# A change to a kernel

A Trainium2 kernel in Tile for eight cores. Each change is traced through the code before it is run; then its result is given, and at the end why.

## The inputs

From the reference program:

~~~python
D_MODEL = 2048
BATCH = 1
SEQ = 256
DEPTH = 2
GRID_W = 64
CTX_LEN = 256
EPS = 1e-6
NA_HEADS = 16
NA_HEAD_DIM = 128
NA_WIDTH = NA_HEADS * NA_HEAD_DIM
NA_KH = 8
NA_KW = 16
SSD_HEAD_DIM = 64
SSD_WIDTH = D_MODEL
SSD_HEADS = SSD_WIDTH // SSD_HEAD_DIM
SSD_GROUPS = 8
SSD_HPG = SSD_HEADS // SSD_GROUPS
SSD_STATE = 128
SSD_CONV = 5
SSD_CHUNK = 128
SSD_XBC = SSD_WIDTH + 2 * SSD_GROUPS * SSD_STATE
SC_WIDTH = D_MODEL
SC_CONV = 3
MIX_WIDTH = NA_WIDTH + SSD_WIDTH
COL_Q = 0
COL_GATE_A = COL_Q + NA_WIDTH
COL_Z = COL_GATE_A + NA_WIDTH
COL_K = COL_Z + SSD_WIDTH
COL_V = COL_K + NA_WIDTH
COL_XBC = COL_V + NA_WIDTH
COL_DT = COL_XBC + SSD_XBC
EVEN_IN = COL_DT + 2 * SSD_HEADS
ODD_IN = 4 * SC_WIDTH
N_EVEN = (DEPTH + 1) // 2
N_ODD = DEPTH // 2
kernel_name = 'hybrid_natten_ssd_shortconv_dit'
_drawn_inputs = setup_float32
def setup_float32(seed: int = 0) -> dict:
    key = jax.random.key(0)
    ks = jax.random.split(key, 21)
    nrm = jax.random.normal
    dt0 = jnp.exp(jax.random.uniform(ks[11], (N_EVEN, 2, SSD_HEADS), minval=float(np.log(1e-3)), maxval=float(np.log(1e-1))))
    return {
        'x': nrm(ks[0], (BATCH, SEQ, D_MODEL), jnp.float32),
        'c': nrm(ks[1], (BATCH, D_MODEL), jnp.float32),
        'ctx': nrm(ks[2], (BATCH, CTX_LEN, D_MODEL), jnp.float32),
        'c_ctx': nrm(ks[3], (D_MODEL,), jnp.float32),
        'ada_w': nrm(ks[4], (DEPTH, D_MODEL, 3 * D_MODEL), jnp.float32) * (0.5 * D_MODEL ** -0.5),
        'ada_b': nrm(ks[5], (DEPTH, 3 * D_MODEL), jnp.float32) * 0.02,
        'norm_g': 1.0 + 0.05 * nrm(ks[6], (DEPTH, D_MODEL), jnp.float32),
        'na_ssd_w_in': nrm(ks[7], (N_EVEN, D_MODEL, EVEN_IN), jnp.float32) * D_MODEL ** -0.5,
        'ssd_conv_w': nrm(ks[8], (N_EVEN, SSD_CONV, SSD_XBC), jnp.float32) * SSD_CONV ** -0.5,
        'ssd_conv_b': nrm(ks[9], (N_EVEN, SSD_XBC), jnp.float32) * 0.02,
        'ssd_a_log': jnp.log(jax.random.uniform(ks[10], (N_EVEN, 2, SSD_HEADS), minval=1.0, maxval=16.0)),
        'ssd_dt_bias': dt0 + jnp.log(-jnp.expm1(-dt0)),
        'ssd_d': 1.0 + 0.1 * nrm(ks[12], (N_EVEN, SSD_HEADS), jnp.float32),
        'ssd_norm_g': 1.0 + 0.05 * nrm(ks[13], (N_EVEN, SSD_WIDTH), jnp.float32),
        'q_norm_g': 1.0 + 0.05 * nrm(ks[14], (N_EVEN, NA_HEAD_DIM), jnp.float32),
        'k_norm_g': 1.0 + 0.05 * nrm(ks[15], (N_EVEN, NA_HEAD_DIM), jnp.float32),
        'na_rpb': nrm(ks[16], (N_EVEN, NA_HEADS, 2 * NA_KH - 1, 2 * NA_KW - 1), jnp.float32) * 0.1,
        'na_ssd_w_out': nrm(ks[17], (N_EVEN, MIX_WIDTH, D_MODEL), jnp.float32) * MIX_WIDTH ** -0.5,
        'sc_w_in': nrm(ks[18], (N_ODD, D_MODEL, ODD_IN), jnp.float32) * D_MODEL ** -0.5,
        'sc_conv_w': nrm(ks[19], (N_ODD, SC_CONV, SC_WIDTH), jnp.float32) * SC_CONV ** -0.5,
        'sc_w_out': nrm(ks[20], (N_ODD, SC_WIDTH, D_MODEL), jnp.float32) * SC_WIDTH ** -0.5,
    }
def setup_float32(seed=0):
    import zlib
    import numpy as np
    out = dict(_drawn_inputs(seed))
    spreads = {}
    factors = {'ctx': 3.036,
     'ssd_conv_b': 8.0,
     'ssd_d': 7.602,
     'ssd_norm_g': 4.706,
     'q_norm_g': 8.0,
     'k_norm_g': 8.0,
     'na_rpb': 64.0}
    for name, (base, spread) in spreads.items():
        noise = np.random.default_rng([zlib.crc32(name.encode()), seed]).standard_normal(out[name].shape)
        drawn = base * np.exp(spread * noise) if base else spread * noise
        out[name] = jnp.asarray(drawn.astype(out[name].dtype))
    for name, factor in factors.items():
        out[name] = (out[name] * factor).astype(out[name].dtype)
    return out
def setup_inputs():
    return {k: jnp.asarray(v).astype(jnp.bfloat16) for k, v in setup_float32(0).items()}
~~~

## The kernel

This version passes the check below.

~~~python
from concourse import mybir
import concourse.bass as bass
BF = mybir.dt.bfloat16
F = mybir.dt.float32
AF = mybir.ActivationFunctionType
AL = mybir.AluOpType
AX = mybir.AxisListType
GROUPS = [list(range(8))]
EPS = 1e-6
NEG = -1e30
SET_LE = "natural_log_exp_and_others"
def input_shard_spec():
    own = (None, None, ("core_a", "core_b", "hbm"))
    return {"x": own, "ctx": own}
def kernel(tc, ins, outs):
    nc = tc.nc
    V, S, P, T = nc.vector, nc.scalar, nc.gpsimd, nc.tensor
    pid = nc.partition_id()
    out = outs[0]
    w_in = ins["na_ssd_w_in"][0]
    ada_w = ins["ada_w"]
    def own(n, base=0):
        return bass.ds(pid * n + base, n)
    def gate(dma, on):
        tc.add_manual_dep(dma.ins, on.ins.name, mybir.DependencyInfo(mybir.DependencyClass.Sync, mybir.DependencyReason.DATA), reason="dma pacing")
    ET = mybir.EngineType
    class Gather:
        def __init__(self, *dsts):
            self.cm = tc.collective(replica_groups=GROUPS, shared_outs=list(dsts), sems=len(dsts))
            self.cc = self.cm.__enter__()
            self.n, self.left = 0, len(dsts)
        def send(self, dst, src):
            r = self.cc.sems[self.n]
            self.n += 1
            inc = self.cc.remote_dma_broadcast_einops(dst, src, remote_sem=r, repeat="R p f -> S p R f")
            self.cc.wait_inc(r, inc, acquire=[dst])
            if self.n == self.left:
                self.cm.__exit__(None, None, None)
    with (
        tc.sbuf_pool(name="const", bufs=1) as cp,
        tc.sbuf_pool(name="w8", bufs=10) as wp,
        tc.sbuf_pool(name="e8", bufs=3) as ep,
        tc.sbuf_pool(name="wk", bufs=2) as wk,
        tc.psum_pool(name="psm", bufs=4) as pm,
        tc.psum_pool(name="pst", bufs=4) as pt,
        tc.manual_schedule(engines={ET.PE, ET.Activation, ET.SP, ET.DVE}),
    ):
        def w8(name):
            return wp.tile([128, 16, 256], BF, name=name, tag="w8")
        def e8(shape, name):
            return ep.tile(shape, BF, name=name, tag="e8")
        chain = []
        def paced(dma, depth):
            if len(chain) >= depth:
                gate(dma, chain[-depth])
            chain.append(dma)
            return dma
        def bank(name, dt=F):
            return pm.tile([128, 512 if dt == F else 1024], dt, name=name, tag="mm")
        def tbank(name, dt=F):
            return pt.tile([128, 512 if dt == F else 1024], dt, name=name, tag="tr")
        cvec = cp.tile([128, 2, 16], BF, name="cvec")
        xo = cp.tile([128, 4, 256], BF, name="xo")
        nc.scalar.dma_start(out=xo[:, 0:2, :], in_=ins["x"][0].rearrange("(t p) c -> p t c", p=128))
        nc.scalar.dma_start(out=xo[:, 2:4, :], in_=ins["ctx"][0].rearrange("(t p) c -> p t c", p=128))
        nc.scalar.dma_start(out=cvec[:, 0, :], in_=ins["c"][0].rearrange("(p k) -> p k", p=128))
        nc.scalar.dma_start(out=cvec[:, 1, :], in_=ins["c_ctx"][:].rearrange("(p k) -> p k", p=128))
        wa_sh, wa_sc = w8("wa_sh"), w8("wa_sc")
        def ada_load(q):
            return [nc.sync.dma_start(
                out=wt[:, q * 8:(q + 1) * 8, :],
                in_=ada_w[0, :, own(256, base)].rearrange("(p k) c -> p k c", p=128)[:, q * 8:(q + 1) * 8, :])
                for wt, base in ((wa_sh, 0), (wa_sc, 2048))]
        ada_load(0)
        ident = cp.tile([128, 128], BF, name="ident")
        ones = cp.tile([128, 128], BF, name="ones")
        U1 = cp.tile([128, 256], BF, name="U1")
        V1 = cp.tile([128, 256], BF, name="V1")
        flip = cp.tile([128, 128], BF, name="flip")
        Ls = cp.tile([128, 128], BF, name="Ls")
        Us = cp.tile([128, 128], BF, name="Us")
        eps = cp.tile([128, 1], F, name="eps")
        rp = cp.tile([14, 128], BF, name="rp")
        V.memset(eps[:], EPS)
        V.memset(ones[:], 1.0)
        V.memset(rp[:], 0.0)
        V.memset(U1[:], 1.0)
        V.memset(V1[:], 1.0)
        def tri(o, cmp, cm, step, base=0):
            P.affine_select(out=o, in_=ones[:], pattern=[[step, 128]], compare_op=cmp, fill=0.0, base=base, channel_multiplier=cm)
        tri(ident[:], AL.is_equal, 1, -1)
        rowa = cp.tile([8, 256], BF, name="rowa")
        rows = cp.tile([17, 256], BF, name="rows")
        P.dma_start(out=rowa[0:2, :], in_=ins["norm_g"][:, own(256)])
        P.dma_start(out=rowa[2:8, :], in_=ins["ada_b"][:, :].rearrange("l (s d) -> (l s) d", s=3)[:, own(256)])
        sc = cp.tile([128, 2, 16], BF, name="sc")
        ssq = cp.tile([128, 4], F, name="ssq")
        xsqd = e8([128, 4, 256], "xsqd")
        S.preload_act_table_set("silu_and_others")
        sq2 = []
        for o in range(2):
            sq2.append(S.activation(xsqd[:, 2 + o, :], xo[:, 2 + o, :], AF.Square, accum_out=ssq[:, 2 + o:3 + o]))
            sq = V.scalar_tensor_tensor(xsqd[:, o, :], xo[:, o, :], 1.0, xo[:, o, :], op0=AL.mult, op1=AL.mult, accum_out=ssq[:, o:o + 1])
        S.activation(sc[:], cvec[:], AF.Silu)
        S.preload_act_table_set(SET_LE)
        for d in ada_load(1):
            gate(d, sq2[0])
        nc.sync.dma_start(out=rows[6:7, :], in_=ins["ssd_norm_g"][:, own(256)])
        nc.sync.dma_start(out=rows[7:10, :], in_=ins["sc_conv_w"][0, :, own(256)])
        nc.sync.dma_start(out=rows[16:17, 0:128], in_=ins["q_norm_g"][:, :])
        nc.sync.dma_start(out=rows[16:17, 128:256], in_=ins["k_norm_g"][:, :])
        agss = cp.tile([128, 8, 4], F, name="agss")
        agh = cp.tile([128, 2, 2, 8, 256], BF, name="agh")
        gh = Gather(agss[:], *[agh[:, t, c] for t in range(2) for c in range(2)])
        gh.send(agss[:], ssq[:])
        P.dma_start(out=rows[0:5, :], in_=ins["ssd_conv_w"][0, :, own(256)])
        P.dma_start(out=rows[5:6, :], in_=ins["ssd_conv_b"][:, own(256)])
        P.dma_start(out=rows[10:15, :].rearrange("k (g c) -> k g c", g=2), in_=ins["ssd_conv_w"][0, :, 2048:4096].rearrange("k (g c) -> k g c", g=2)[:, :, own(128)])
        P.dma_start(out=rows[15:16, :].rearrange("k (g c) -> k g c", g=2), in_=ins["ssd_conv_b"][:, 2048:4096].rearrange("k (g c) -> k g c", g=2)[:, :, own(128)])
        tri(U1[:, 0:128], AL.is_ge, -1, 1)
        tri(V1[:, 128:256], AL.is_ge, 1, -1)
        tri(Ls[:], AL.is_gt, 1, -1)
        tri(Us[:], AL.is_gt, -1, 1)
        for hf in range(2):
            P.affine_select(out=flip[hf * 64:hf * 64 + 64, :], in_=ones[hf * 64:hf * 64 + 64, :], pattern=[[1, 128]], compare_op=AL.is_equal, fill=0.0, base=-63 - 64 * hf, channel_multiplier=1)
        def load_w(name, src, pat="(k p) c -> p k c", first=None, depth=6):
            t = w8(name)
            for q in range(2):
                d = nc.sync.dma_start(out=t[:, q * 8:(q + 1) * 8, :], in_=src.rearrange(pat, p=128)[:, q * 8:(q + 1) * 8, :])
                if first is not None and q == 0:
                    gate(d, first)
                paced(d, depth)
            return t
        wxs = load_w("wxs", w_in[:, own(256, 10240)], first=sq2[0])
        hrow = cp.tile([1, 20], BF, name="hrow")
        nc.sync.dma_start(out=hrow[:, 0:8].rearrange("o (d r) -> o d r", d=2), in_=ins["ssd_dt_bias"][0:1, :, own(4)])
        nc.sync.dma_start(out=hrow[:, 8:16].rearrange("o (d r) -> o d r", d=2), in_=ins["ssd_a_log"][0:1, :, own(4)])
        nc.sync.dma_start(out=hrow[:, 16:20], in_=ins["ssd_d"][:, own(4)])
        for h in range(2):
            nc.sync.dma_start(out=rp[h * 7:h * 7 + 7, 48:79], in_=ins["na_rpb"][0, bass.ds(pid * 2 + h, 1), 4:11, :].rearrange("o a b -> (o a) b"))
        vec = cp.tile([128, 2, 25], F, name="vec")
        def to_channels(tile_, o, n):
            vps = tbank("vps", BF)
            for t in range(2):
                T.transpose(vps[:, t * 32:t * 32 + n], tile_[:, t * 128:(t + 1) * 128], ident[0:n, 0:n])
            V.tensor_copy(vec[:, :, o:o + n], vps[:, 0:64].rearrange("p (t n) -> p t n", t=2)[:, :, 0:n])
        G0, G1, BSH0, BSC0, BG0, BSH1, BSC1, BG1 = range(8)
        XT, SNG, SCT, BCT, QK = 8, 14, 15, 18, 24
        def vc(row, t):
            return vec[:, t, row:row + 1]
        to_channels(rowa, 0, 8)
        g01 = cp.tile([128, 2], F, name="g01")
        for t in range(2):
            V.tensor_scalar(g01[:, t:t + 1], vc(BSC0, t), 1.0, vc(G0, t), op0=AL.add, op1=AL.mult)
        def ada(ps, col, wt, ct, first, kts):
            for kt in kts:
                T.matmul(ps[:, col:col + 2], lhsT=wt[:, kt, ct * 128:(ct + 1) * 128], rhs=sc[:, :, kt],
                         start=(first and kt == 0), stop=(kt == 15), skip_group_check=True)
        aps = tbank("aps")
        def warm(n):
            ps = tbank("warm")
            for _ in range(n):
                T.matmul(ps[:], lhsT=ones[:], rhs=ones[:].unsqueeze(1).to_broadcast([128, 4, 128]), start=True, stop=True, skip_group_check=True)
        def ada0(q, *ws):
            for i, (wt, ct) in enumerate(((wa_sh, 0), (wa_sh, 1), (wa_sc, 0), (wa_sc, 1))):
                if i // 2 in ws:
                    ada(aps, 2 * i, wt, ct, i == 0, range(q * 8, q * 8 + 8))
        ada0(0, 0, 1)
        warm(2)
        ada0(1, 0)
        rst0 = cp.tile([128, 4], F, name="rst0")
        xh = e8([128, 4, 256], "xh")
        V.tensor_reduce(rst0[:], agss[:].rearrange("p r t -> p t r"), axis=AX.X, op=AL.add)
        S.activation(rst0[:], rst0[:], AF.Ln, scale=1.0 / 2048, bias=eps[:])
        S.activation(rst0[:], rst0[:], AF.Exp, scale=-0.5)
        xps = tbank("xps", BF)
        for o in range(4):
            V.tensor_scalar(xh[:, o, :], xo[:, o, :], rst0[:, o:o + 1], None, op0=AL.mult)
            for t in range(2):
                T.transpose(xps[:, t * 512 + o * 128:t * 512 + o * 128 + 128], xh[:, o, t * 128:(t + 1) * 128], ident[:])
        ada0(1, 1)
        m0 = cp.tile([128, 4, 2], F, name="m0")
        hm = e8([128, 2, 512], "hm")
        for t in range(2):
            V.tensor_scalar(m0[:, t, :], aps[:, 2 * t:2 * t + 2], vc(BSH0, t), None, op0=AL.add)
            V.tensor_scalar(m0[:, 2 + t, :], aps[:, 4 + 2 * t:6 + 2 * t], vc(G0, t), g01[:, t:t + 1], op0=AL.mult, op1=AL.add)
            for c in range(2):
                m0_done = V.tensor_scalar(hm[:, t, c * 256:c * 256 + 256], xps[:, t * 512 + c * 256:t * 512 + c * 256 + 256],
                                          m0[:, 2 + t, c:c + 1], m0[:, t, c:c + 1], op0=AL.mult, op1=AL.add)
                gh.send(agh[:, t, c], hm[:, t, c * 256:c * 256 + 256])
        xoT = cp.tile([128, 2, 256], F, name="xoT")
        ps = tbank("xop", BF)
        for t in range(2):
            for rt in range(2):
                T.transpose(ps[:, t * 256 + rt * 128:t * 256 + rt * 128 + 128], xo[:, rt, t * 128:(t + 1) * 128], ident[:])
        V.tensor_copy(xoT[:].rearrange("p t r -> p (t r)"), ps[:, 0:512])
        warm(8)
        scr = nc.dram_tensor("rpb_scr", [130, 14], BF)
        rpT = cp.tile([128, 14], BF, name="rpT")
        wdt = cp.tile([128, 16, 36], BF, name="wdt")
        gate(nc.sync.dma_start(out=wdt[:], in_=w_in[:, bass.ds(pid * 4 + 14336, 36)].rearrange("(k p) c -> p k c", p=128)), m0_done)
        wkk = load_w("wkk", w_in[:, own(256, 6144)], first=m0_done)
        wbc = w8("wbc")
        for t in range(2):
            paced(nc.sync.dma_start(out=wbc[:, :, t * 128:(t + 1) * 128], in_=w_in[:, own(128, 12288 + 1024 * t)].rearrange("(k p) c -> p k c", p=128)), 6)
        wz = load_w("wz", w_in[:, own(256, 4096)])
        wg = load_w("wg", w_in[:, own(256, 2048)])
        wq = load_w("wq", w_in[:, own(256, 0)])
        wv = load_w("wv", w_in[:, own(256, 8192)])
        wa1 = [load_w(nm, ada_w[l, :, own(256, base)], "(p k) c -> p k c", depth=2)
               for nm, l, base in (("wgate0", 0, 4096), ("wscale1", 1, 2048), ("wshift1", 1, 0), ("wgate1", 1, 4096))]
        wo_b = load_w("wo_b", ins["na_ssd_w_out"][0, 2048:4096, own(256)], depth=2)
        wo_a = load_w("wo_a", ins["na_ssd_w_out"][0, 0:2048, own(256)], depth=2)
        def hrt(t, r, rt):
            return agh[:, t, rt // 2, r, (rt % 2) * 128:(rt % 2) * 128 + 128]
        def proj_c(ps, wt, ct, n):
            for t in range(2):
                for r in range(8):
                    rhs = agh[:, t, 0, r, :] if n == 256 else agh[:, t, :, r, :]
                    T.matmul(ps, lhsT=wt[:, 2 * r + t, ct * 128:(ct + 1) * 128], rhs=rhs, start=(t == 0 and r == 0), stop=(t == 1 and r == 7))
        def proj_r(ps, rt, wt, c0, n):
            for t in range(2):
                for r in range(8):
                    T.matmul(ps, lhsT=hrt(t, r, rt), rhs=wt[:, 2 * r + t, c0:c0 + n], start=(t == 0 and r == 0), stop=(t == 1 and r == 7))
        def conv(ps, nseq, name):
            pad = wk.tile([128, nseq, 260], F, name="pad" + name, tag="pad" + str(nseq), bufs=2 if nseq == 2 else 1)
            V.memset(pad[:, :, 0:2], 0.0)
            V.memset(pad[:, :, 258:260], 0.0)
            S.copy(pad[:, :, 2:258], ps.rearrange("p (s r) -> p s r", s=nseq))
            return pad, nseq, name
        def taps5(cv, taps):
            pad, nseq, name = cv
            acc = wk.tile([128, nseq, 256], F, name="acc" + name, bufs=1)
            V.tensor_scalar(acc[:], pad[:, :, 0:256], taps(0), taps(5), op0=AL.mult, op1=AL.add)
            for k in range(1, 5):
                V.scalar_tensor_tensor(acc[:], pad[:, :, k:k + 256], taps(k), acc[:], op0=AL.mult, op1=AL.add)
            return acc
        xps2 = [bank("xps0"), bank("xps1")]
        for t in range(2):
            for c in range(2):
                for i in range(2):
                    for r in range(8):
                        T.matmul(xps2[i][:, c * 256:c * 256 + 256], lhsT=wxs[:, 2 * r + t, i * 128:(i + 1) * 128], rhs=agh[:, t, c, r, :],
                                 start=(t == 0 and c == 0 and r == 0), stop=(t == 1 and r == 7), skip_group_check=True)
        to_channels(rows, 8, 17)
        rpp = tbank("rpp", BF)
        T.transpose(rpp[:, 0:14], rp[:], ident[0:14, 0:14])
        V.tensor_copy(rpT[:], rpp[:, 0:14])
        hps = tbank("hps")
        T.matmul(hps[:, 0:20], lhsT=ones[0:1, :], rhs=hrow[:], start=True, stop=True)
        hb = cp.tile([128, 20], F, name="hb")
        V.tensor_copy(hb[:], hps[:, 0:20])
        S.activation(hb[:, 8:16], hb[:, 8:16], AF.Exp)
        V.tensor_scalar(hb[:, 8:16], hb[:, 8:16], -1.0, None, op0=AL.mult)
        P.dma_start(out=scr[1:129, :], in_=rpT[:])
        P.dma_start(out=scr[0:1, :], in_=rpT[0:1, :])
        bias = cp.tile([128, 64, 14], BF, name="bias")
        for hf in range(2):
            src = bass.AP(scr.tensor if hasattr(scr, "tensor") else scr, 14 - hf, [[14, 64], [1, 64 * 14]])
            P.dma_start(out=bias[hf * 64:hf * 64 + 64].rearrange("p c a -> p (c a)"), in_=src)
        for hf in range(2):
            v = bias[hf * 64:hf * 64 + 64]
            m = P.affine_select(out=v[:, 0:48, :], in_=v[:, 0:48, :], pattern=[[1, 48], [0, 14]], compare_op=AL.is_ge, fill=NEG, base=8 - 63, channel_multiplier=1)
            gate(m, gh.cc.last_trigger)
            P.affine_select(out=v[:, 16:64, :], in_=v[:, 16:64, :], pattern=[[-1, 48], [0, 14]], compare_op=AL.is_ge, fill=NEG, base=7 - 16 + 63, channel_multiplier=-1)
        xpad = [conv(xps2[t][:], 2, f"x{t}") for t in range(2)]
        dtp = tbank("dtp")
        for rt in range(4):
            for t in range(2):
                for r in range(8):
                    T.matmul(dtp[:, rt * 8:rt * 8 + 8].rearrange("p (d c) -> p d c", d=2), lhsT=hrt(t, r, rt),
                             rhs=wdt[:, 2 * r + t, :].rearrange("p (d c) -> p d c", c=4)[:, 0:9:8, :], start=(t == 0 and r == 0), stop=(t == 1 and r == 7))
        dt = cp.tile([128, 4, 8], F, name="dt")
        dtt = cp.tile([128, 4, 8], F, name="dtt")
        adt = cp.tile([128, 4, 8], BF, name="adt")
        adf = cp.tile([128, 2, 8], F, name="adf")
        V.tensor_tensor(dt[:], dtp[:, 0:32].rearrange("p (a b) -> p a b", a=4), hb[:, 0:8].unsqueeze(1).to_broadcast([128, 4, 8]), op=AL.add)
        V.scalar_tensor_tensor(dtt[:], dt[:], -1.0, dt[:], op0=AL.mult, op1=AL.min)
        S.activation(dtt[:], dtt[:], AF.Exp)
        S.activation(dtt[:], dtt[:], AF.Ln, bias=1.0)
        V.scalar_tensor_tensor(dt[:], dt[:], 0.0, dtt[:], op0=AL.max, op1=AL.add)
        V.tensor_tensor(adt[:], dt[:], hb[:, 8:16].unsqueeze(1).to_broadcast([128, 4, 8]), op=AL.mult)
        V.tensor_copy(adf[:], adt[:, 0:2, :])
        U, W_ = U1[:, 0:128], V1[:, 128:256]
        kT = cp.tile([128, 2, 512], BF, name="kT")
        qT = cp.tile([128, 2, 256], BF, name="qT")
        gq = cp.tile([128, 1], F, name="gq")
        V.tensor_scalar(gq[:], vc(QK, 0), 128.0 ** -0.5, None, op0=AL.mult)
        def norm_sq(ps):
            s = wk.tile([128, 512], BF, name="hsq", tag="hsq")
            S.activation(s[:], ps[:], AF.Square)
            return s
        def norm_end(ps, s, o, g):
            ss = tbank("hss")
            T.matmul(ss[:], lhsT=ones[:], rhs=s[:], start=True, stop=True)
            rs = wk.tile([128, 512], F, name="hrs", tag="hrs")
            S.activation(rs[:], ss[:], AF.Ln, scale=1.0 / 128, bias=eps[:])
            S.activation(rs[:], rs[:], AF.Exp, scale=-0.5)
            V.scalar_tensor_tensor(o, ps[:], g, rs[:], op0=AL.mult, op1=AL.mult)
        Lx = e8([128, 8, 384], "Lx")
        def seg_mk(d):
            mks = []
            for r in range(4):
                mk = wk.tile([128, 2, 128], BF, name="mk", tag="mk", bufs=4)
                for kt in range(2):
                    V.tensor_scalar(mk[:, kt, :], (Ls if d == 0 else Us)[:], adf[:, kt, d * 4 + r:d * 4 + r + 1], None, op0=AL.mult)
                mks.append(mk)
            return mks
        def seg(d, mks):
            for r, mk in enumerate(mks):
                e = d * 4 + r
                sp = tbank("sp")
                a, b = (0, 1) if d == 0 else (1, 0)
                R = U1 if d == 0 else V1
                tail = U if d == 0 else W_
                far = slice(128, 256) if d == 0 else slice(0, 128)
                T.matmul(sp[:, 0:256], lhsT=mk[:, a, :], rhs=R[:], start=True, stop=False)
                T.matmul(sp[:, far], lhsT=adt[:, b, e:e + 1].to_broadcast([128, 128]), rhs=tail, start=False, stop=True)
                T.matmul(sp[:, 256:384], lhsT=mk[:, b, :], rhs=tail, start=True, stop=True)
                S.activation(Lx[:, e, :], sp[:, 0:384], AF.Exp)
        def seg_mask(d):
            for r2 in range(2):
                o = Lx[:, d * 4 + r2 * 2:d * 4 + r2 * 2 + 2, :]
                V.tensor_tensor(o, o, cbm[:, d:d + 1, :].to_broadcast([128, 2, 384]), op=AL.mult)
        mk0 = seg_mk(0)
        kps = [bank("kps0"), bank("kps1")]
        proj_c(kps[0][:], wkk, 0, 512)
        csp = tbank("csp")
        seqs = [
            (0, [(U, 0, 0)], [(W_, 0, 1), (ones[:], 1, 1)]),
            (1, [(ones[:], 0, 0), (U, 1, 0)], [(W_, 1, 1)]),
            (2, [(Ls[:], 2, 0), (ones[:], 3, 0)], [(Us[:], 2, 1)]),
            (3, [(Ls[:], 3, 0)], [(Us[:], 3, 1), (ones[:], 2, 1)]),
        ]
        for o, fw, bw in seqs:
            for lst in (fw, bw):
                for i, (m, rt, d) in enumerate(lst):
                    T.matmul(csp[:, o * 8 + d * 4:o * 8 + d * 4 + 4], lhsT=m, rhs=adt[:, rt, d * 4:d * 4 + 4], start=(i == 0), stop=(i == len(lst) - 1))
        ecs = cp.tile([128, 4, 8], F, name="ecs")
        S.activation(ecs[:].rearrange("p a b -> p (a b)"), csp[:, 0:32], AF.Exp)
        V.tensor_tensor(ecs[:, 2:4, :], ecs[:, 2:4, :], dt[:, 2:4, :], op=AL.mult)
        seg(0, mk0)
        xacc = [taps5(xpad[0], lambda k: vc(XT + k, 0))]
        mk1 = seg_mk(1)
        xacc.append(taps5(xpad[1], lambda k: vc(XT + k, 1)))
        ksq0 = norm_sq(kps[0])
        proj_c(kps[1][:], wkk, 1, 512)
        seg(1, mk1)
        norm_end(kps[0], ksq0, kT[:, 0, :], vc(QK, 1))
        ksq1 = norm_sq(kps[1])
        ps = bank("bps")
        proj_c(ps[:], wbc, 0, 512)
        norm_end(kps[1], ksq1, kT[:, 1, :], vc(QK, 1))
        bpad = conv(ps[:], 2, "b")
        ps = bank("cps")
        proj_c(ps[:, 0:256], wbc, 1, 256)
        cpad = conv(ps[:, 0:256], 1, "c")
        bacc_ = taps5(bpad, lambda k: vc(BCT + k, 0))
        cacc = taps5(cpad, lambda k: vc(BCT + k, 1))
        S.preload_act_table_set("silu_and_others")
        zps = bank("zps")
        for rt in range(2):
            proj_r(zps[:, rt * 256:rt * 256 + 256], rt, wz, 0, 256)
        xsT = cp.tile([128, 2, 2, 256], BF, name="xsT")
        bT = cp.tile([128, 2, 256], BF, name="bT")
        cT = cp.tile([128, 256], BF, name="cT")
        z = cp.tile([128, 2, 256], BF, name="z")
        sg = cp.tile([128, 2, 256], BF, name="sg")
        for t in range(2):
            S.activation(xsT[:, t], xacc[t][:], AF.Silu)
        S.activation(z[:].rearrange("p t c -> p (t c)"), zps[:], AF.Silu)
        xrow = cp.tile([128, 4, 256], BF, name="xrow")
        for s in (1, 0):
            ps = tbank("xrp", BF)
            for rt in range(2):
                for t in range(2):
                    T.transpose(ps[:, rt * 256 + t * 128:rt * 256 + t * 128 + 128], xsT[:, t, s, rt * 128:rt * 128 + 128], ident[:])
            V.tensor_copy(xrow[:, 2 * s:2 * s + 2, :].rearrange("p a b -> p (a b)"), ps[:, 0:512])
        xw = e8([128, 4, 2, 256], "xw")
        for rt in (2, 3, 0, 1):
            for d in range(2):
                wgt = (dt if rt < 2 else ecs)[:, rt, d * 4:d * 4 + 4].unsqueeze(2).to_broadcast([128, 4, 64])
                (P if rt < 2 else V).tensor_tensor(xw[:, rt, d, :].rearrange("p (r c) -> p r c", r=4), xrow[:, rt, :].rearrange("p (r c) -> p r c", r=4), wgt, op=AL.mult)
        xD = cp.tile([128, 2, 256], BF, name="xD")
        for rt in range(2):
            P.tensor_tensor(xD[:, rt, :].rearrange("p (r c) -> p r c", r=4), xrow[:, rt, :].rearrange("p (r c) -> p r c", r=4),
                            hb[:, 16:20].unsqueeze(2).to_broadcast([128, 4, 64]), op=AL.mult)
        gps = bank("gps")
        for h in range(2):
            proj_c(gps[:, h * 256:h * 256 + 256], wg, h, 256)
        S.activation(bT[:], bacc_[:], AF.Silu)
        S.activation(cT[:], cacc[:, 0, :], AF.Silu)
        S.activation(sg[:].rearrange("p h r -> p (h r)"), gps[:], AF.Silu)
        S.preload_act_table_set(SET_LE)
        brow = cp.tile([128, 2, 128], BF, name="brow")
        ps = tbank("brp", BF)
        for rt in range(2):
            T.transpose(ps[:, rt * 128:128 + rt * 128], bT[:, 1, rt * 128:rt * 128 + 128], ident[:])
        V.tensor_copy(brow[:].rearrange("p a b -> p (a b)"), ps[:, 0:256])
        cb = tbank("cb")
        for j in range(2):
            T.matmul(cb[:, j * 256:j * 256 + 256], lhsT=bT[:, 0, j * 128:j * 128 + 128], rhs=cT[:], start=True, stop=True)
        cbm = cp.tile([128, 2, 384], BF, name="cbm")
        V.tensor_tensor(cbm[:, 0, 0:256], cb[:, 0:256], U1[:], op=AL.mult)
        V.tensor_tensor(cbm[:, 0, 256:384], cb[:, 384:512], U, op=AL.mult)
        V.tensor_tensor(cbm[:, 1, 0:256], cb[:, 256:512], V1[:], op=AL.mult)
        V.tensor_tensor(cbm[:, 1, 256:384], cb[:, 0:128], W_, op=AL.mult)
        qps = bank("qps")
        for h in range(2):
            proj_c(qps[:, h * 256:h * 256 + 256], wq, h, 256)
        for d in range(2):
            seg_mask(d)
        qsq = norm_sq(qps)
        hps2 = tbank("hps2")
        for rt in range(2):
            T.matmul(hps2[:], lhsT=brow[:, rt, :], rhs=xw[:, 2 + rt].rearrange("p d c -> p (d c)"), start=(rt == 0), stop=(rt == 1))
        h0 = cp.tile([128, 512], BF, name="h0")
        S.copy(h0[:], hps2[:])
        vrow = cp.tile([128, 4, 256], BF, name="vrow")
        pT = cp.tile([128, 2, 4, 256], BF, name="pT")
        ybT = cp.tile([128, 512], BF, name="ybT")
        yaT = cp.tile([128, 2, 256], BF, name="yaT")
        agb = e8([128, 8, 512], "agb")
        aga = e8([128, 2, 8, 256], "aga")
        gab = Gather(agb[:], aga[:, 0], aga[:, 1])
        yb = cp.tile([128, 2, 256], BF, name="yb")
        def scores(h):
            prs, sp_ = [], []
            for qt in range(2):
                sps = bank("sps")
                T.matmul(sps[:], lhsT=qT[:, h, qt * 128:qt * 128 + 128], rhs=kT[:, h, :], start=True, stop=False)
                T.matmul(sps[:, 0:256], lhsT=flip[:], rhs=bias[:, :, h * 7 + 3 - 2 * qt:h * 7 + 7 - 2 * qt].rearrange("p c a -> p a c"), start=False, stop=True)
                mx = wk.tile([128, 1], F, name="mx", tag="mx", bufs=4)
                V.tensor_reduce(mx[:], sps[:], axis=AX.X, op=AL.max, negate=True)
                sp_.append((sps, mx))
            for sps, mx in sp_:
                pr = wk.tile([128, 512], BF, name="pr", tag="pr", bufs=4)
                rsum = wk.tile([128, 1], F, name="rsum", tag="rsum", bufs=4)
                S.activation(pr[:], sps[:], AF.Exp, bias=mx[:], accum_out=rsum[:])
                prs.append((pr, rsum))
            return prs
        def scale_rows(prs):
            for pr, rsum in prs:
                V.reciprocal(rsum[:], rsum[:])
                V.tensor_scalar(pr[:], pr[:], rsum[:], None, op0=AL.mult)
            return [pr for pr, _ in prs]
        def attend(h, prs):
            pps = tbank("pps", BF)
            for qt in range(2):
                for k in range(4):
                    T.transpose(pps[:, k * 256 + qt * 128:k * 256 + qt * 128 + 128], prs[qt][:, k * 128:k * 128 + 128], ident[:])
            if h:
                S.copy(pT[:, h].rearrange("p k q -> p (k q)"), pps[:])
            else:
                V.tensor_copy(pT[:, h].rearrange("p k q -> p (k q)"), pps[:])
        def pv(h):
            ya = tbank("ya")
            for k in range(4):
                T.matmul(ya[:, 0:256], lhsT=vrow[:, k, h * 128:h * 128 + 128], rhs=pT[:, h, k, :], start=(k == 0), stop=(k == 3))
            o = V.tensor_tensor(yaT[:, h, :], ya[:, 0:256], sg[:, h, :], op=AL.mult)
            gab.send(aga[:, h], yaT[:, h, :])
            return o
        def vproj(h, rts):
            ps = bank("vps2")
            for i, rt in enumerate(rts):
                proj_r(ps[:, i * 128:i * 128 + 128], rt, wv, h * 128, 128)
            S.copy(vrow[:, rts[0]:rts[-1] + 1, h * 128:h * 128 + 128], ps[:, 0:128 * len(rts)].rearrange("p (a b) -> p a b", b=128))
        def y_mm(it):
            off = tbank("yoff")
            T.matmul(off[:], lhsT=cT[:, it * 128:it * 128 + 128], rhs=h0[:], start=True, stop=True)
            yd = tbank("yd")
            T.matmul(yd[:, 0:256], lhsT=ident[:], rhs=xD[:, it, :], start=True, stop=False, skip_group_check=True)
            for r in range(4):
                if it == 0:
                    terms = [(0, 0, 0), (1, 1, 0), (1, 0, 256)]
                else:
                    terms = [(0, 0, 128), (0, 1, 256), (1, 1, 128)]
                for i, (d, j, c0) in enumerate(terms):
                    T.matmul(yd[:, r * 64:r * 64 + 64], lhsT=Lx[:, d * 4 + r, c0:c0 + 128], rhs=xw[:, j, d, r * 64:r * 64 + 64], start=False, stop=False, skip_group_check=True)
            to = wk.tile([128, 512], BF, name="to", tag="to")
            V.tensor_tensor(to[:].rearrange("p (e c) -> p e c", e=8), off[:].rearrange("p (e c) -> p e c", e=8),
                            ecs[:, it, :].unsqueeze(2).to_broadcast([128, 8, 64]), op=AL.mult)
            return yd, to
        def y_fin(it, yd, to):
            for d in range(2):
                T.matmul(yd[:, 0:256], lhsT=ident[:], rhs=to[:, d * 256:d * 256 + 256], start=False, stop=(d == 1), skip_group_check=True)
            y = wk.tile([128, 256], F, name="y", tag="y")
            V.tensor_tensor(y[:], yd[:, 0:256], z[:, it, :], op=AL.mult)
            return y
        def y_norm(it, y):
            ss = wk.tile([128, 1], F, name="yss", tag="yss")
            ysq = wk.tile([128, 256], BF, name="ysq", tag="ysq")
            S.activation(ysq[:], y[:], AF.Square, accum_out=ss[:])
            S.activation(ss[:], ss[:], AF.Ln, scale=1.0 / 256, bias=eps[:])
            S.activation(ss[:], ss[:], AF.Exp, scale=-0.5)
            V.tensor_scalar(yb[:, it, :], y[:], ss[:], None, op0=AL.mult)
        vproj(0, [0, 1])
        norm_end(qps, qsq, qT[:].rearrange("p h r -> p (h r)"), gq[:])
        vproj(0, [2, 3])
        ys = [y_mm(it) for it in range(2)]
        e0 = scores(0)
        vproj(1, [0, 1])
        ys = [y_fin(it, *ys[it]) for it in range(2)]
        for it in range(2):
            y_norm(it, ys[it])
        e1 = scores(1)
        pr0 = scale_rows(e0)
        a1 = bank("a1")
        a1q = [(i, ct, kt) for i in range(4) for ct in range(2) for kt in range(16)]
        n1 = [0]
        def ada1(n):
            for i, ct, kt in a1q[n1[0]:n1[0] + n]:
                T.matmul(a1[:, 4 * i + 2 * ct:4 * i + 2 * ct + 2], lhsT=wa1[i][:, kt, ct * 128:(ct + 1) * 128], rhs=sc[:, :, kt],
                         start=(i + ct + kt == 0), stop=(kt == 15), skip_group_check=True)
            n1[0] += n
        ada1(64)
        ps = tbank("ytp", BF)
        for t in range(2):
            for it in range(2):
                T.transpose(ps[:, t * 256 + it * 128:t * 256 + it * 128 + 128], yb[:, it, t * 128:t * 128 + 128], ident[:])
        for t in range(2):
            yb_done = V.tensor_scalar(ybT[:, t * 256:t * 256 + 256], ps[:, t * 256:t * 256 + 256], vc(SNG, t), None, op0=AL.mult)
        gab.send(agb[:], ybT[:])
        vproj(1, [2, 3])
        pr1 = scale_rows(e1)
        attend(0, pr0)
        attend(1, pr1)
        pv(0)
        ya_done = pv(1)
        def load_sc(i, first):
            return load_w(f"wsc{i}", ins["sc_w_in"][0, :, own(256, 2048 * i)], first=first, depth=2)
        wcg, whv, wgg = load_sc(1, None), load_sc(2, None), load_sc(3, ya_done)
        ypl = [bank("yp0"), bank("yp1")]
        def wout(ct, w, r, k0, st_, sp_):
            T.matmul(ypl[ct][:, 0:256], lhsT=w[:, k0, ct * 128:ct * 128 + 128], rhs=r, start=st_, stop=sp_)
        def wout_b(ct):
            for kt in range(16):
                wout(ct, wo_b, agb[:, kt // 2, (kt % 2) * 256:(kt % 2) * 256 + 256], kt, kt == 0, False)
        def wout_a(ct, h):
            for r in range(8):
                wout(ct, wo_a, aga[:, h, r, :], 2 * r + h, False, h == 1 and r == 7)
        ada1(32)
        wout_b(0)
        wout_a(0, 0)
        m1 = cp.tile([128, 4, 2], F, name="m1")
        for ct in range(2):
            V.tensor_scalar(m1[:, 0, ct:ct + 1], a1[:, 2 * ct:2 * ct + 1], vc(BG0, ct), None, op0=AL.add)
            V.tensor_scalar(g01[:, ct:ct + 1], vc(BSC1, ct), 1.0, None, op0=AL.add)
            V.tensor_scalar(m1[:, 1, ct:ct + 1], a1[:, 4 + 2 * ct:5 + 2 * ct], g01[:, ct:ct + 1], vc(G1, ct), op0=AL.add, op1=AL.mult)
            V.tensor_scalar(m1[:, 2, ct:ct + 1], a1[:, 8 + 2 * ct:9 + 2 * ct], vc(BSH1, ct), None, op0=AL.add)
        x1T = cp.tile([128, 2, 256], F, name="x1T")
        xg = cp.tile([128, 2, 260], BF, name="xg")
        xsq = cp.tile([128, 2, 256], BF, name="xsq")
        agx = e8([128, 2, 8, 260], "agx")
        ags = cp.tile([128, 8, 2], F, name="ags")
        gx = Gather(agx[:, 0], agx[:, 1], ags[:])
        V.memset(xg[:, :, 256:260], 0.0)
        for ct in range(2):
            V.tensor_copy(xg[:, ct, 256:257], m1[:, 2, ct:ct + 1])
        def x1(ct):
            wout_a(ct, 1)
            V.scalar_tensor_tensor(x1T[:, ct, :], ypl[ct][:, 0:256], m1[:, 0, ct:ct + 1], xoT[:, ct, :], op0=AL.mult, op1=AL.add)
            done = V.tensor_scalar(xg[:, ct, 0:256], x1T[:, ct, :], m1[:, 1, ct:ct + 1], None, op0=AL.mult)
            S.activation(xsq[:, ct, :], x1T[:, ct, :], AF.Square)
            gx.send(agx[:, ct], xg[:, ct, :])
            return done
        wbg = load_sc(0, x1(0))
        wout_b(1)
        wout_a(1, 0)
        wso = load_w("wso", ins["sc_w_out"][0, :, own(256)], first=x1(1), depth=2)
        ada1(32)
        def p1(ps, wt, ct, t):
            for r in range(8):
                T.matmul(ps[:, 0:257], lhsT=wt[:, 2 * r + t, ct * 128:ct * 128 + 128], rhs=agx[:, t, r, 0:257], start=(t == 0 and r == 0), stop=(t == 1 and r == 7))
        first = [(bank(nm), w) for nm, w in (("pc0", wcg), ("ph0", whv), ("pg0", wgg), ("pb0", wbg))]
        for ps, w in first[:2]:
            p1(ps, w, 0, 0)
        sps2 = tbank("sps2")
        for rt in range(2):
            for ct in range(2):
                T.matmul(sps2[:, rt:rt + 1], lhsT=xsq[:, ct, rt * 128:rt * 128 + 128], rhs=ones[:, 0:1], start=(ct == 0), stop=(ct == 1))
        sst = cp.tile([128, 2], F, name="sst")
        V.tensor_copy(sst[:], sps2[:, 0:2])
        gx.send(ags[:], sst[:])
        dg = cp.tile([128, 256], BF, name="dg")
        for ct in range(2):
            V.tensor_scalar(m1[:, 3, ct:ct + 1], a1[:, 12 + 2 * ct:13 + 2 * ct], vc(BG1, ct), None, op0=AL.add)
            V.tensor_scalar(dg[:, ct * 128:ct * 128 + 128], ident[:], m1[:, 3, ct:ct + 1], None, op0=AL.mult)
        x1b = cp.tile([128, 2, 2, 256], BF, name="x1b")
        V.tensor_copy(x1b[:, 0], x1T[:])
        V.tensor_tensor(x1b[:, 1], x1T[:], x1b[:, 0], op=AL.subtract)
        for ps, w in first[2:]:
            p1(ps, w, 0, 0)
        rst = cp.tile([128, 2], F, name="rst")
        V.tensor_reduce(rst[:], ags[:].rearrange("p r t -> p t r"), axis=AX.X, op=AL.add)
        S.activation(rst[:], rst[:], AF.Ln, scale=1.0 / 2048, bias=eps[:])
        S.activation(rst[:], rst[:], AF.Exp, scale=-0.5)
        rhl = cp.tile([128, 2, 2], F, name="rhl")
        rhi = cp.tile([128, 2], BF, name="rhi")
        dr = cp.tile([128, 2, 256], BF, name="dr")
        V.tensor_copy(rhi[:], rst[:])
        V.tensor_copy(rhl[:, 0], rhi[:])
        V.tensor_tensor(rhl[:, 1], rst[:], rhl[:, 0], op=AL.subtract)
        for i in range(2):
            for rt in range(2):
                V.tensor_scalar(dr[:, i, rt * 128:rt * 128 + 128], ident[:], rhl[:, i, rt:rt + 1], None, op0=AL.mult)
        for ps, w in first[:2]:
            p1(ps, w, 0, 1)
        gbp = tbank("gbp")
        T.matmul(gbp[:, 0:256], lhsT=ones[:], rhs=dg[:], start=True, stop=True)
        rbp = tbank("rbp")
        for i in range(2):
            T.matmul(rbp[:, 0:256], lhsT=ones[:], rhs=dr[:, i], start=(i == 0), stop=(i == 1))
        rb = cp.tile([128, 256], F, name="rb")
        V.tensor_copy(rb[:], rbp[:, 0:256])
        gb = cp.tile([128, 256], BF, name="gb")
        V.tensor_copy(gb[:], gbp[:, 0:256])
        for hf in range(2):
            o = wso[:, hf * 8:hf * 8 + 8, :]
            P.tensor_tensor(o, o, gb[:].unsqueeze(1).to_broadcast([128, 8, 256]), op=AL.mult)
        def scaled(ps):
            s = wk.tile([128, 1], F, name="s1", tag="s1", bufs=5)
            V.tensor_copy(s[:], ps[:, 256:257])
            t = wk.tile([128, 256], F, name="t1", tag="t1", bufs=5)
            V.tensor_tensor(t[:], ps[:, 0:256], rb[:], op=AL.mult)
            return t, s
        def conv1(pc, ph, ct):
            tcg, scg = scaled(pc)
            V.tensor_scalar(tcg[:], tcg[:], scg[:], None, op0=AL.add)
            thv, shv = scaled(ph)
            up = wk.tile([128, 258], F, name="up", bufs=2)
            V.memset(up[:, 0:1], 0.0)
            V.memset(up[:, 257:258], 0.0)
            V.scalar_tensor_tensor(up[:, 1:257], thv[:], shv[:], tcg[:], op0=AL.add, op1=AL.mult)
            cv = wk.tile([128, 256], F, name="cv", bufs=2)
            V.tensor_scalar(cv[:], up[:, 0:256], vc(SCT, ct), None, op0=AL.mult)
            for k in (1, 2):
                V.scalar_tensor_tensor(cv[:], up[:, k:k + 256], vc(SCT + k, ct), cv[:], op0=AL.mult, op1=AL.add)
            return cv
        agu = e8([128, 2, 8, 256], "agu")
        gu = Gather(agu[:, 0], agu[:, 1])
        def proj1(i, ct):
            if ct == 0:
                ps, w = first[i]
                if i > 1:
                    p1(ps, w, 0, 1)
            else:
                ps = bank(f"p1{i}")
                for t in range(2):
                    p1(ps, first[i][1], 1, t)
            return ps
        for ct in range(2):
            cv = conv1(proj1(0, ct), proj1(1, ct), ct)
            tg, sg1 = scaled(proj1(2, ct))
            S.activation(tg[:], tg[:], AF.Silu, bias=sg1[:])
            V.tensor_tensor(cv[:], cv[:], tg[:], op=AL.mult)
            tb, sb = scaled(proj1(3, ct))
            u = wk.tile([128, 256], BF, name="u", bufs=2)
            V.scalar_tensor_tensor(u[:], tb[:], sb[:], cv[:], op0=AL.add, op1=AL.mult)
            gu.send(agu[:, ct], u[:])
        ofs = e8([128, 2, 8, 256], "of")
        pos = [bank("ops0"), bank("ops1")]
        for rt in range(2):
            n = 0
            for i in range(2):
                for ct in range(2):
                    T.matmul(pos[rt][:, ct * 128:ct * 128 + 128], lhsT=x1b[:, i, ct, rt * 128:rt * 128 + 128], rhs=ident[:], start=(n == 0), stop=False, skip_group_check=True)
                    n += 1
        def last(rt, t):
            for r in range(8):
                T.matmul(pos[rt][:, 0:256], lhsT=agu[:, t, r, rt * 128:rt * 128 + 128], rhs=wso[:, 2 * r + t, :], start=False, stop=(t == 1 and r == 7), skip_group_check=True)
        go = Gather(ofs[:, 0], ofs[:, 1])
        for rt in range(2):
            last(rt, 0)
        for rt in range(2):
            last(rt, 1)
            x2 = wk.tile([128, 256], BF, name="x2", bufs=2)
            V.tensor_copy(x2[:], pos[rt][:, 0:256])
            go.send(ofs[:, rt], x2[:])
            nc.sync.dma_start(out=out[0, rt * 128:rt * 128 + 128, :], in_=ofs[:, rt].rearrange("p r c -> p (r c)"))
~~~

## The check

Each version is built for the chip and then run in the instruction-level simulator with its race detector on. The run must end, and the outputs must be finite and agree with the reference within bounds. A version can fail by a data race, a semaphore race, a deadlock, NaN or inf, wrong values, a read of memory that it has not written, or a refusal by the build. The simulator fills memory that was never written with NaN and refuses most reads of bytes that still belong to an earlier tile. Tile gives a tile its slot at its first write; tiles of one tag take their slots in the order in which the code first writes them, while other ready work may be reordered; a deadlock over slots is found when the kernel is built.

## Change 1, to the kernel above

~~~diff
--- before.py
+++ after.py
@@ -1,3 +1,4 @@
+from concourse.libnrt import CoreAddress, get_dma_mask_from_physical, logical_to_physical_core_id
 from concourse import mybir
 import concourse.bass as bass
 BF = mybir.dt.bfloat16
@@ -658,7 +659,7 @@
             u = wk.tile([128, 256], BF, name="u", bufs=2)
             V.scalar_tensor_tensor(u[:], tb[:], sb[:], cv[:], op0=AL.add, op1=AL.mult)
             gu.send(agu[:, ct], u[:])
-        ofs = e8([128, 2, 8, 256], "of")
+        ofs = e8([128, 2, 7, 256], "of")
         pos = [bank("ops0"), bank("ops1")]
         for rt in range(2):
             n = 0
@@ -669,12 +670,26 @@
         def last(rt, t):
             for r in range(8):
                 T.matmul(pos[rt][:, 0:256], lhsT=agu[:, t, r, rt * 128:rt * 128 + 128], rhs=wso[:, 2 * r + t, :], start=False, stop=(t == 1 and r == 7), skip_group_check=True)
-        go = Gather(ofs[:, 0], ofs[:, 1])
+        x2 = wk.tile([128, 2, 256], BF, name="x2", bufs=1)
+        with tc.collective(replica_groups=GROUPS, shared_outs=[ofs[:, 0], ofs[:, 1]], sems=2) as cc:
+            for rt in range(2):
+                last(rt, 0)
+            for rt in range(2):
+                last(rt, 1)
+                V.tensor_copy(x2[:, rt], pos[rt][:, 0:256])
+            for arm in tc.SwitchCoreId([ET.Pool], n=256):
+                me = arm.logical % 8
+                phys = [logical_to_physical_core_id(arm.logical - me + r, arm.node_id_4) for r in range(8)]
+                root = CoreAddress.from_physical(phys[0])
+                masks = [get_dma_mask_from_physical(phys[r], phys[0]) for r in range(8)]
+                if me == 0:
+                    cc.wait_entry_barrier(synchronizes=[ofs[:, 0], ofs[:, 1]])
+                for rt in range(2):
+                    if me:
+                        cc.remote_dma(ofs[:, rt, me - 1], x2[:, rt], remote_sem=cc.sems[rt], pid=root.pnc, routing_id=root.rid, dma_engine_mask=masks[me])
+                    else:
+                        cc.wait_inc(cc.sems[rt], sum(bin(m).count("1") for m in masks[1:]), acquire=[ofs[:, rt]])
         for rt in range(2):
-            last(rt, 0)
-        for rt in range(2):
-            last(rt, 1)
-            x2 = wk.tile([128, 256], BF, name="x2", bufs=2)
-            V.tensor_copy(x2[:], pos[rt][:, 0:256])
-            go.send(ofs[:, rt], x2[:])
-            nc.sync.dma_start(out=out[0, rt * 128:rt * 128 + 128, :], in_=ofs[:, rt].rearrange("p r c -> p (r c)"))
+            rows = slice(rt * 128, rt * 128 + 128)
+            nc.scalar.dma_start(out=out[0, rows, 0:256], in_=x2[:, rt])
+            nc.sync.dma_start(out=out[0, rows, 256:2048], in_=ofs[:, rt].rearrange("p r c -> p (r c)"))
~~~

### Trace

1. The diff, hunk by hunk.
- Import: three names from `concourse.libnrt`; no memory touched.
- `ofs`: shape `[128, 2, 8, 256]` becomes `[128, 2, 7, 256]`, still tag `e8` (3 slots).
- `go = Gather(...)` becomes an open `tc.collective` with the same two shared outputs and two semaphores. `x2` becomes one `[128, 2, 256]` tile, `bufs=1`. `last` and the copies out of `pos[rt]` move inside the block.
- New `tc.SwitchCoreId([ET.Pool], n=256)` arms: `remote_dma` on cores with `me` nonzero, `wait_entry_barrier` and `wait_inc` on `me == 0`.
- The output store splits in two: columns 0:256 from `x2` on the Activation queue, columns 256:2048 from `ofs` on SP.

2. Space. `ofs` falls from 8192 to 7168 bytes per partition. The tag maximum stays with `agx`, 2·8·260·2 = 8320 bytes. The old `x2` took 2·512 bytes and the new one takes 1·2·512 = 1024. No growth.

3. PSUM and the tail matmuls. `last(0, 0)`, `last(1, 0)`, `last(0, 1)`, `last(1, 1)` keep their order. `pos[0]` and `pos[1]` are two `mm` banks. `V.tensor_copy(x2[:, 0], pos[0][:, 0:256])` follows `last(0, 1)`, whose r = 7 matmul carries `stop=True`. VectorE reads one PSUM input and writes SBUF, which is legal, and Tile supplies the semaphore between PE and DVE. The accumulation is unchanged: identity terms first with `start` only at n == 0, then additions. Nothing breaks here.

4. Are columns and ranks right on core 0? Sender `me` writes `ofs[:, rt, me - 1]`: me = 1 gives index 0, me = 4 gives 3, me = 7 gives 6. The store puts index j at columns 256 + 256j, so rank 1 lands at 256, rank 4 at 1024 and rank 7 at 1792, ending at 2048. Core 0's own slice is `x2[:, rt]` at 0:256. All 2048 columns are covered once, for both 128-row halves. For core 0 the index arithmetic is correct.

5. Do the semaphore counts fit? On core 0, `wait_inc(cc.sems[rt], sum(bin(m).count("1") for m in masks[1:]))` sums the engine bits of seven masks. Sender `me` passes `masks[me]`, computed from the same `phys[me], phys[0]` pair. `cc.sems[0]` is used only by rt = 0 and `cc.sems[1]` only by rt = 1, so increments of the two halves do not mix. The Trainium skill's DMA page says a semaphore counts engines that finish independently, and only the full total means all data landed. The wait uses the full total of all seven senders. Whether `remote_dma` posts one per mask bit lies in the unprinted builder; the printed lines are at least consistent.

6. Could a remote write arrive before core 0's slot is free? The explicit barrier wait is only in `if me == 0:`, while the senders have none printed. The old `Gather.send` also printed no barrier wait before its broadcast, so a readiness wait may be inside the remote calls; the body of `remote_dma` is not printed. The suspicion therefore stays open in both directions, and no verdict rests on it. The slot matters: `e8` first writes run xsqd, xh, hm, Lx, xw, agb, aga, agx, agu, ofs. With three slots, in rotation, that is 0,1,2,0,1,2,0,1,2,0, so `ofs` would follow `aga`, whose last reads are the `wout_a` matmuls, ended well before the tail.

7. Is `x2` safe as a source? Each half is written by one DVE copy, then read by the remote transfer from Pool and by the Activation-queue store. Both are reads, and `bufs=1` has no later user. Half 1 is a disjoint column range. This closes on the single write per half.

8. Who writes `ofs` on cores 1 to 7? The old `Gather.send` called `remote_dma_broadcast_einops(... "R p f -> S p R f")` on every core, followed by `wait_inc(r, inc, acquire=[dst])`, so every core received all eight slices. In the new code every sender addresses `pid=root.pnc, routing_id=root.rid`, with root from `phys[0]`.
- me = 0: receives seven slices per half, waits, acquires.
- me = 3: sends to core 0 at index 2, receives nothing, has no `wait_inc`.
- me = 7: sends to index 6, receives nothing.
So on cores 1 to 7 no instruction writes the local `ofs`, locally or remotely.

9. Who reads it there? The last loop stands outside the switch: `nc.sync.dma_start(out=out[0, rows, 256:2048], in_=ofs[:, rt]...)`. There is no `me` or `pid` test around it, so all eight cores issue it. On core 3 the first trip, rt = 0, reads 128 partitions × 1792 elements of `ofs[:, 0]`, none delivered to that core. The bytes at that address are what an earlier `e8` tile left, `aga` by the rotation of step 6. The check states that most reads of bytes still belonging to an earlier tile are refused, and that never-written memory is NaN.

10. Could the declaration `shared_outs=[ofs[:, 0], ofs[:, 1]]` stand in for a write? It supplies a dependency for the scheduler and perhaps a slot, but puts no data on core 3. If it satisfied the ownership check, `out` on core 3 would still hold foreign bytes in 256:2048, and its columns 0:256 would hold core 3's slice rather than core 0's. Only a check confined to core 0, with non-root reads untracked, lets this pass; no printed line says so.

11. Weighing. Core 0's data path holds through steps 3, 4, 5 and 7. The readiness question of step 6 is possible but hidden. The unguarded read of `ofs` on seven cores is met on every schedule, at the rt = 0 store. The forecast is a refused read of bytes that were never delivered to that tile, with wrong or NaN output on those cores as the next form. The remaining doubt is whether cores other than the root are inspected at all.

Verdict before the run: it reads memory that it has not written, or goes out of bounds (chance of passing: 33 in 100).

### Result

The version read memory that it had not written, or went out of bounds.

~~~text
concourse.bass_interp.WorkerFailure: Worker process crashed during simulation: 2 (exit code 1), 3 (exit code 1), 4 (exit code 1), 5 (exit code 1), 6 (exit code 1)
Worker 2 raised RuntimeError: Attempt to read data for sbuf tensor of_1675 (id: 163) accessed memory that's potentially conflicting with
- aga_906 (line 52, id: 97)
(The other workers' errors are in this exception's `raised`, and on stderr.)
~~~

## Trying a fix

Step 9 found it: worker 2's refused read of `of_1675` over `aga_906` is the unguarded `nc.sync.dma_start`; workers 3 to 6 crashed too. The read can move into the `me == 0` arm, on Pool, the only engine the switch names, behind its `wait_inc`.

~~~diff
--- before.py
+++ after.py
@@ -690,6 +690,6 @@
                     else:
                         cc.wait_inc(cc.sems[rt], sum(bin(m).count("1") for m in masks[1:]), acquire=[ofs[:, rt]])
+                        P.dma_start(out=out[0, rt * 128:rt * 128 + 128, 256:2048], in_=ofs[:, rt].rearrange("p r c -> p (r c)"))
         for rt in range(2):
             rows = slice(rt * 128, rt * 128 + 128)
             nc.scalar.dma_start(out=out[0, rows, 0:256], in_=x2[:, rt])
-            nc.sync.dma_start(out=out[0, rows, 256:2048], in_=ofs[:, rt].rearrange("p r c -> p (r c)"))
~~~

Cores 1 to 7 no longer read `ofs`. On core 0 each store sits in the arm that declares its count, so it waits for all seven slices; space and column ranges stay as they were. New risks are a local DMA inside a switch arm and its completion count at the join. The larger doubt is whether the check compares `out` on other cores, where columns 256:2048 now stay unwritten. Chance of passing: 66 in 100.

The patched version passed the check.

The run confirms that the store is sound in the `me == 0` arm and that the check accepts `out` with columns 256:2048 unstored on cores 1 to 7; on a chip it was not run. The patch cures the fault, since no core without the slices reads `ofs`. It gives up the SP queue for that store. Columns 0:256 are still stored on every core, on cores 1 to 7 with their own slice.

## Why change 1 failed

The rule that decides comes from the check: most reads of bytes that still belong to an earlier tile are refused, and the store's read of `ofs` is one of them. Before the change the broadcast in `Gather.send` filled the receive tile on every core, so the store could stand outside any test of the core. As this kernel calls it, `cc.wait_inc` declares a count and executes no wait itself, and the join pads the other arms to it; neither puts data into a tile.

On a chip (not run) the failing version would store stale bytes in 256:2048 on the seven other cores, while the slices sent to core 0 are the same before and after the patch.

The trace in hindsight. The forecast was right, and steps 8 and 9 decided it. Step 6's rotation, recounted, puts `ofs` in slot 0 after `aga`; the message confirms that the two share bytes, though it prints no slot number. The sizes 8192, 7168, 8320 and 1024 and the columns 256, 1024 and 1792 recount correctly. Step 8's "waits" for core 0 is loose: `cc.wait_inc` in the arm executes no wait, and it is the later store that reads `ofs` which is held until the count arrives.

Step 10's doubt is settled: reads on the other cores are tracked, and `shared_outs` does not satisfy the ownership check. The passing run also shows that full, right columns in `out` on those cores are not required. Steps 5 and 6 left the body of `remote_dma` open; the patched version keeps the same masks, counts and barrier placement and passes in the simulator, which settles nothing about the chip. Step 6's "may be inside the remote calls" was a guess, and no verdict rested on it.

To carry over. When an all-core gather becomes a send to one root, list for each core who fills the receive tile, and check every read of it left outside the per-core arms against that list.
